# A change to a kernel

A Trainium2 kernel in Tile. Each change is traced through the code before it is run; then its result is given, and at the end why.

## The inputs

From the reference program:

~~~python
D_MODEL = 1024
BATCH = 1
SEQ = 256
DEPTH = 1
DEC_BATCH = 8
DEC_SEQ = 8
PAST_LEN = 1024
PAGE_SIZE = 128
N_HEADS = 16
HEAD_DIM = 64
KV_HEADS = 2
GROUP = N_HEADS // KV_HEADS
CMP_BLOCK = 32
CMP_STRIDE = 16
CMP_HIDDEN = 2 * HEAD_DIM
SEL_BLOCK = 64
N_SELECT = 16
N_LOCAL = 2
WINDOW = 512
Q_BLOCK = 128
KV_SLOTS = 4
D_INNER = D_MODEL
SSM_HEAD_DIM = 64
SSM_HEADS = D_INNER // SSM_HEAD_DIM
SSM_GROUPS = 4
HEADS_PER_GROUP = SSM_HEADS // SSM_GROUPS
D_STATE = 128
CONV_W = 4
CONV_DIM = D_INNER + 2 * SSM_GROUPS * D_STATE
SSD_CHUNK = 128
N_EXPERT_GROUPS = 4
EXPERTS_PER_GROUP = 8
N_EXPERTS = N_EXPERT_GROUPS * EXPERTS_PER_GROUP
TOP_K_IN_GROUP = 2
D_EXPERT = 512
EPS = 1e-6
IN_SPLITS = (N_HEADS * HEAD_DIM, 6 * KV_HEADS * HEAD_DIM, 3 * N_HEADS, D_INNER, CONV_DIM, SSM_HEADS, 2 * D_MODEL)
D_IN_PROJ = N_HEADS * HEAD_DIM + 6 * KV_HEADS * HEAD_DIM + 3 * N_HEADS + D_INNER + CONV_DIM + SSM_HEADS + 2 * D_MODEL
kernel_name = 'hybrid_nsa_mamba2_hmoe_step'
~~~

## The kernel

This version passes the check below. Parts that the changes do not touch are left out, as marked.

~~~python
import math
import numpy as np
from contextlib import ExitStack, nullcontext
import concourse.bass as bass
import concourse.tile as tile
from concourse import mybir
from concourse._compat import with_exitstack
F32 = mybir.dt.float32
F32R = mybir.dt.float32r
BF16 = mybir.dt.bfloat16
I32 = mybir.dt.int32
U32 = mybir.dt.uint32
AF = mybir.ActivationFunctionType
OP = mybir.AluOpType
AX = mybir.AxisListType
PSUM = bass.MemoryType.PSUM
NEG = -1.0e30
EPS = 1e-6
WARM = (10, 4, 20, 4, 4)
SSD_ORDER = (1, 0, 0, 1, 0, 1, 0)
ATT_ORDER = (0, 1, 0, 1, 1, 0)
RING_AHEAD = (1, 2, 1, 1, 3, 5, 0)
RATES = (6, 3, 1.1, 1)
RING_SLOTS = (8, 5, 2, 2, 1)
T = 320
NP = 256
SLOTS = 64
BIGROW = 100000.0
def _slopes():
    return np.exp2(-8.0 * np.arange(1, 17, dtype=np.float32) / 16).astype(np.float32)
def _consts():
    i = np.arange(128)
    j = np.arange(64)
    blk = j // 8
    t = j % 8
    parts = {}
    def put(d, name, a):
        a = np.asarray(a, np.float32)
        full = np.zeros((128, a.shape[1]), np.float32)
        full[:a.shape[0]] = a
        d[name] = full
    A, B = {}, {}
    put(A, "ident", np.eye(128))
    put(A, "iota1", np.tile(np.arange(1, 65), (128, 1)))
    put(A, "iota0", np.tile(np.arange(32), (128, 1)))
    put(A, "g4321", np.tile(np.array([4, 3, 2, 1]), (128, 1)))
    put(A, "p64x4", (i % 64)[:, None] * 4)
    put(A, "U", i[:, None] <= i[None, :])
    put(A, "LS", i[:, None] > i[None, :])
    same = blk[:, None] == blk[None, :]
    put(A, "U8", same & (j[:, None] <= j[None, :]))
    put(A, "bsel", blk[:, None] == np.arange(8)[None, :])
    put(A, "bs4", (i % 32 // 8)[:, None] == np.arange(4)[None, :])
    put(A, "L8", same & (j[:, None] > j[None, :]))
    put(A, "bd64", np.kron(np.eye(2), np.ones((64, 64))) / 64.0)
    row = np.arange(128)
    rb, rt = row // 32, row % 32
    u8p = np.zeros((64, 2, 128))
    for h in range(2):
        for r in range(128):
            if rt[r] < 8:
                u8p[:, h, r] = (blk == h * 4 + rb[r]) & (t <= rt[r])
    put(A, "u8p", u8p.reshape(64, 256))
    put(A, "tsel", (t[:, None] == np.arange(8)[None, :]))
    s2 = _slopes().reshape(2, 8)
    put(A, "isl", 1.0 / s2[(i // 64)])
    put(A, "nsl", np.tile(np.repeat(-s2.T[:, :, None], 2, 2).reshape(1, 32), (128, 1)))
    put(A, "psl", np.tile(s2.T.reshape(1, 16), (128, 1)))
# ... lines 69 to 87 left out
    put(B, "jid", np.tile(np.arange(16), (128, 1)))
# ... lines 89 to 110 left out
    ca = np.concatenate(list(A.values()), 1)
    cb = np.concatenate(list(B.values()), 1)
    return ca, offs[0], cb, offs[1]
def _bcast(ap, n, off, pattern):
    return bass.AP(tensor=ap.tensor, offset=ap.offset + off, ap=[[0, n]] + pattern)
def _drive(main, fill=(), rate=1.0):
# ... lines 117 to 122 left out
    while any(alive[:len(main)]):
        order = sorted((k for k in range(len(streams)) if alive[k]), key=lambda k: vt[k])
        for k in order:
            if cond[k] is not None:
# ... lines 127 to 133 left out
            except StopIteration:
                alive[k] = False
                break
            if callable(c):
# ... lines 138 to 143 left out
class _Body:
    def __init__(s, ctx, tc, I, O, ca_off, cb_off, stop=None, dbg=None):
        s.ctx, s.tc, s.nc, s.I, s.O = ctx, tc, tc.nc, I, O
        s.ao, s.bo = ca_off, cb_off
        s.stop = stop
        s.dbg = dbg or {}
        s.flags = set()
        s.n = 0
    def pool(s, name, bufs=1, side="left", space=None):
        kw = dict(name=name, bufs=bufs, reuse_waits="tile")
        if space is not None:
            kw["space"] = space
        else:
            kw["side"] = side
        return s.tc.alloc_tile_pool(**kw)
    def dump(s, name, ap):
        if name in s.dbg:
            s.nc.sync.dma_start(s.dbg[name], ap)
    def ca(s, name, rows=128):
        o, n = s.ao[name]
        if o < s.na:
            return s.cA[:rows, o:o + n]
        return s.cA2[:rows, o - s.na:o - s.na + n]
    def cb(s, name, rows=128):
        o, n = s.bo[name]
        return s.cB[:rows, o:o + n]
    def ps_set(s, **bufs):
        if s.psx is not None:
            s.psx.release()
        s.pb = bufs
        s.psx = s.pool("psx", space=PSUM)
    def ps(s, tag, shape, dt=F32):
        s.n += 1
        if tag == "mm" and tag not in s.pb:
            return s.psm.tile(shape, dt, name=f"{tag}{s.n}", tag=tag, bufs=2)
        return s.psx.tile(shape, dt, name=f"{tag}{s.n}", tag=tag, bufs=s.pb[tag])
    def tl(s, pool, shape, dt, tag, bufs=1):
        s.n += 1
        return pool.tile(shape, dt, name=f"{tag}_{s.n}", tag=tag, bufs=bufs)
    def mm(s, out, lhsT, rhs, start, stop):
        return s.nc.tensor.matmul(out, lhsT, rhs, start=start, stop=stop, skip_group_check=True)
    def warm(s, n, after=None, tag="tp"):
        if n:
            i = s.ca("ident")
            p = s.ps(tag, [128, 128])
            with s.tc.issue_after(after.ins) if after is not None else nullcontext():
                for _ in range(n):
                    s.mm(p, i, i, True, True)
    def tr(s, out, in_, k=128):
        return s.nc.tensor.transpose(out, in_, s.ca("ident")[:k, :k])
    def setup(s):
# ... lines 195 to 208 left out
        s.pd = s.tc.alloc_tile_pool(name="pd", bufs=1, space=bass.MemoryType.DRAM)
# ... lines 210 to 227 left out
    def setup2(s):
# ... lines 229 to 264 left out
        s.sng = c[:, 80:88]
        s.pe = c[:, 88:120].rearrange("p (k f) -> p k f", k=2)
        s.n2 = s.tl(s.pc, [128, 8], F32, "n2")
        nc.gpsimd.tensor_copy(s.n2, c[:, 120:128])
# ... lines 269 to 282 left out
    def sgather(s, b):
        return s.gather(b, 1, s.pB, 1) if b % 3 == 2 else s.gather(b, 1, s.praw, 2)
    def gather(s, b, half, pool, bufs, tag="raw"):
        tab = s.I["cache_kv"].rearrange("l a t (h s) g d -> (l a t h) (s g d)", h=2)
        c = s.tl(pool, [128, 4, 2, 256], F32, tag, bufs=bufs)
        for t in range(4):
            for j in range(2):
                s.nc.gpsimd.indirect_dma_start(
                    out=c[:, t, j], out_offset=None, in_=tab,
                    in_offset=bass.IndirectOffsetOnAxis(ap=s.idx[:, j * 2 + half, b * 4 + t:b * 4 + t + 1], axis=0))
        return c
    def rms_small(s, ss, out, n, scale, keep=lambda a: a):
        nc = s.nc
        keep(nc.scalar.activation(out, ss, AF.Ln, bias=s.eps[:n], scale=scale))
        return keep(nc.scalar.activation(out, out, AF.Exp, scale=-0.5))
    def split(s, hi, lo, src, scale=None):
        nc = s.nc
        if scale is None:
            s.last_split = [nc.scalar.activation(hi, src, AF.Copy),
                            nc.vector.tensor_tensor(lo, src, hi.bitcast(F32), op=OP.subtract)]
        else:
            nc.scalar.activation(hi, src, AF.Copy, scale=scale)
            nc.vector.scalar_tensor_tensor(lo, src, scale, hi.bitcast(F32), op0=OP.mult, op1=OP.subtract)
# ... lines 306 to 311 left out
        def norm(i, n):
            scr = s.tl(s.pst, [128, 1024], F32, "xscr", bufs=3)
            keep(nc.scalar.activation(scr[:n], s.xt[:n, i], AF.Square, accum_out=ss[:n, i:i + 1]))
            s.rms_small(ss[:n, i:i + 1], ss[:n, 4 + i:5 + i], n, 1.0 / 1024, keep)
            keep(nc.vector.scalar_tensor_tensor(scr[:n], s.xt[:n, i], ss[:n, 4 + i:5 + i], s.n1[:n], op0=OP.mult, op1=OP.mult))
            return scr
        def cols(i, n, scr):
            for h in range(2):
                p = s.ps("tp", [128, 4, 128])
                for k in range(4):
                    kk = h * 4 + k
                    tr = s.tr(p[:, k, :n], scr[:n, kk * 128:(kk + 1) * 128], n)
                hi, lo = (x[:, 4 * h:4 * h + 4, i * 128:i * 128 + n] for x in (s.xh, s.xl))
                a = keep(nc.scalar.activation(hi, p[:, :, :n], AF.Copy))
                b = keep(nc.vector.tensor_tensor(lo, p[:, :, :n], hi.bitcast(F32), op=OP.subtract))
            return tr, a, b
# ... lines 328 to 336 left out
    def proj(s, groups, then=None):
        pool = s.pw
        wts = {}
        def load(g):
            if g < len(groups):
                w = s.tl(pool, [128, 8, 256], F32, "w", bufs=2)
                groups[g][0](w)
                wts[g] = w
        def split(q):
            g, view, m, post, x = q
            whl = s.tl(pool, [128, 2, 8, 128], F32R, "whl", bufs=2)
            hi, lo = whl[:, 0], whl[:, 1]
            src = view(wts[g])
            if len(src.shape) == 4:
                a = src.shape[2]
                s.split(hi.rearrange("p k (a c) -> p k a c", a=a), lo.rearrange("p k (a c) -> p k a c", a=a), src)
            else:
                s.split(hi[:, :, :m], lo[:, :, :m], src)
            return hi, lo
        tiles = [(g, v, m, p, x) for g, (l, ts, x) in enumerate(groups) for v, m, p in ts]
# ... lines 357 to 363 left out
        for i, (g, v, m, post, x) in enumerate(tiles):
# ... lines 365 to 375 left out
            for k in range(8):
                s.mm(p[:m], hi[:, k, :m], xh[:, k], k == 0, False)
                s.mm(p[:m], hi[:, k, :m], xl[:, k], False, False)
                s.mm(p[:m], lo[:, k, :m], xh[:, k], False, k == 7)
            post(p)
            yield 3300
    def wload(s, c0, n=256):
        def f(w):
            s.nc.sync.dma_start(w[:, :, :n], s.I["w_in"][0, :, c0:c0 + n].rearrange("(k p) c -> p k c", p=128))
        return f
    def rstd_wide(s, ms, out):
        nc = s.nc
        nc.scalar.activation(out, ms, AF.Ln, bias=s.eps, scale=1.0)
        s.last_rstd = nc.scalar.activation(out, out, AF.Exp, scale=-0.5)
    def norm_rr(s, dst, ps):
        nc = s.nc
        sq = s.tl(s.pst, [128, T], F32, "sq", bufs=2)
        nc.scalar.activation(sq, ps, AF.Square)
        nc.vector.tensor_copy(dst, ps)
        p2 = s.ps("tp", [128, T])
        s.mm(p2, s.ca("bd64"), sq, True, True)
        rr = s.tl(s.pst, [128, T], F32, "rr", bufs=2)
        s.rstd_wide(p2, rr)
        return rr
    def ph_a(s):
# ... lines 401 to 416 left out
        I, O = s.I, s.O
        def post_kv(j):
            def f(p):
# ... lines 420 to 429 left out
                else:
                    t = s.kvT[:, j]
                    nc.vector.tensor_copy(t, p)
                pt = s.ps("tp", [128, 3, 128])
                for i in range(3):
                    n = 128 if i < 2 else 64
                    s.tr(pt[:n, i], t[:, i * 128:i * 128 + n])
                nc.scalar.copy(kvtok[:, 0:2, j * 128:(j + 1) * 128], pt[:, 0:2])
                nc.scalar.copy(kvtok[:64, 2, j * 128:(j + 1) * 128], pt[:64, 2])
                if j in (3, 5):
                    nc.vector.tensor_copy(s.vp[:, :, j // 4], pt[:, 0:2])
                if j == 5:
                    p2 = s.ps("tp", [128, 128])
# ... lines 443 to 451 left out
            def f(p):
                t = s.tl(s.pst, [128, T], F32, "qt", bufs=2)
                rr = s.norm_rr(t, p)
                nc.vector.scalar_tensor_tensor(s.qT[:, r], t[:, 0:256], s.qgs[:, r:r + 1], rr[:, 0:256], op0=OP.mult, op1=OP.mult)
                if r == 4:
                    s.late = s.last_rstd.ins
                for g in range(2):
                    u = slice(g * 64, (g + 1) * 64)
                    nc.vector.scalar_tensor_tensor(s.qbd[u, :, g, r], t[u, 256:320].rearrange("p (b t) -> p b t", t=8),
                                                   s.qg[u], rr[u, 256:320].rearrange("p (b t) -> p b t", t=8),
                                                   op0=OP.mult, op1=OP.mult)
            return f
        groups = []
        for j in range(3):
            groups.append((s.wload(1024 + j * 256),
                           [(lambda w, u=u: w[:, :, u * 128:(u + 1) * 128], 128, post_kv(2 * j + u)) for u in range(2)], None))
        def load_ag(w):
            nc.sync.dma_start(w[:, :, 0:48], I["w_in"][0, :, 1792:1840].rearrange("(k p) c -> p k c", p=128))
            nc.sync.dma_start(w[:, :, 48:64], I["w_in"][0, :, 4912:4928].rearrange("(k p) c -> p k c", p=128))
        groups.append((load_ag, [(lambda w: w[:, :, 0:64], 64, s.post_ag)], None))
        for j in range(4):
            def load_q(w, j=j):
# ... lines 474 to 482 left out
                for g in range(2):
                    nc.sync.dma_start(
                        w[:, :, g * 128:(g + 1) * 128],
                        I["w_in"][0, :, g * 512 + j * 128:g * 512 + j * 128 + 128].rearrange("(k p) c -> p k c", p=128))
            groups.append((load_q, [(lambda w, u=u: w.rearrange("p k (g c) -> p k g c", g=2)[:, :, :, u * 64:(u + 1) * 64],
                                     128, post_q(2 * j + u)) for u in range(2)], None))
        yield from s.proj(groups)
    def post_ag(s, p):
        nc = s.nc
        ag = s.tl(s.pst, [64, T], F32, "agT")
        nc.vector.tensor_copy(ag, p[:64])
        pt = s.ps("tp", [128, 3, 64])
        for i in range(3):
            n = 128 if i < 2 else 64
            s.tr(pt[:n, i], ag[:, i * 128:i * 128 + n], 64)
        raw = s.tl(s.pst, [128, 3, 64], F32, "agraw")
        nc.vector.memset(raw[:, 2], 0.0)
        nc.vector.tensor_copy(raw[:, 0:2], pt[:, 0:2])
        nc.vector.tensor_copy(raw[:64, 2], pt[:64, 2])
        g = s.gtok
        nc.scalar.activation(g, raw[:, :, 0:48], AF.Exp, scale=-1.0)
# ... lines 504 to 531 left out
    def ph_cmp_setup(s):
        nc = s.nc
        P = s.pB = s.pool("pBc", side="right")
# ... lines 535 to 543 left out
        def w1_split(kv):
            for h in range(2):
                u = slice(h * 8, h * 8 + 8)
                s.split(s.w1h[:, kv, u], s.w1l[:, kv, u], w1[kv][:, u])
# ... lines 548 to 555 left out
    def chtile(s):
        s.chn += 1
        p, t = ((s.pB, "ch"), (s.pga, "ga"), (s.pah, "ah"))[s.chn % 3]
        return s.tl(p, [128, 2, 4, 300], F32R, t)
    def ph_b_setup(s):
        nc = s.nc
        P = s.pB = s.pool("pB", side="right")
# ... lines 563 to 570 left out
        R = [slice(g * 64, (g + 1) * 64) for g in range(2)]
# ... lines 572 to 577 left out
    def q2_parts(s, a, b):
        R = [slice(g * 64, (g + 1) * 64) for g in range(2)]
        for g in range(2):
            q = s.qT[R[g], a:b]
            hi = s.q2[R[g], g, a:b]
            s.nc.scalar.activation(hi, q, AF.Copy)
            s.nc.gpsimd.tensor_tensor(s.q2[R[1 - g], g, a:b], q, hi.bitcast(F32), op=OP.subtract)
    def gelu2(s, x, n):
        nc = s.nc
        t = s.tl(s.pB, [128, 292], F32, "gt", bufs=2)[:, :n]
        nc.scalar.activation(t, x, AF.Square)
        nc.vector.scalar_tensor_tensor(t, t, 1.0 / 0.044715, x, op0=OP.add, op1=OP.mult)
        nc.scalar.activation(t, t, AF.Tanh, scale=0.044715 * float(np.sqrt(2.0 / np.pi)))
        nc.vector.scalar_tensor_tensor(x, t, 1.0, x, op0=OP.add, op1=OP.mult)
    def cgather(s, b):
        return s.gather(b, 0, s.pah, 1, "al") if b % 3 == 2 else s.gather(b, 0, s.praw, 2)
    def st_cmp(s):
        nc = s.nc
        P = s.pB
# ... lines 597 to 600 left out
        for kv in range(2):
            for g in range(2):
                v = s.kvT[g * 64:(g + 1) * 64, kv, 0:256].rearrange("p (c e j) -> p j e c", e=8, j=2)
                nc.gpsimd.tensor_copy(pc[0:64, kv, :, g * 18:g * 18 + 16], v[:, 0])
                nc.gpsimd.tensor_copy(pc[64:128, kv, :, g * 18:g * 18 + 16], v[:, 1])
            nc.gpsimd.tensor_copy(pc[:, kv, :, 16], s.pe[:, kv, 0:8])
            nc.gpsimd.tensor_copy(pc[:, kv, :, 17], s.pe[:, kv, 8:16])
        for pr in range(4):
# ... lines 609 to 695 left out
    def recip_gate(s, out, sums, gate):
        nc = s.nc
        nc.vector.tensor_scalar(sums, sums, 1e-30, None, op0=OP.max)
        nc.vector.reciprocal(sums, sums)
        if gate is not None:
            nc.vector.tensor_tensor(out, sums, gate, op=OP.mult)
    def ttr(s, out, psum, bias, mx):
        s.nc.vector.tensor_tensor_reduce(out=out, in0=psum, in1=bias, scale=1.0, scalar=-3.0e38, op0=OP.add, op1=OP.max,
                                         accum_out=mx)
    def ph_b2_setup(s):
        nc = s.nc
        P = s.pB
        nb = s.bo["Dp"][0]
        s.cB = s.tl(P, [128, nb], F32, "cB")
        nc.sync.dma_start(s.cB, s.I["cB"][:, 0:nb])
        s.expb = s.tl(P, [32, 1024], BF16, "expb")
        exf = s.tl(P, [32, 1024], F32, "P", bufs=2)
        o, n = s.bo["expand"]
        nc.sync.dma_start(exf, s.I["cB"][0:32, o:o + n])
        nc.gpsimd.tensor_copy(s.expb, exf)
    def ldw(s, b):
        w = s.tl(s.pB, [128, 4, 256], F32, "wraw", bufs=3)
        s.nc.sync.dma_start(w, s.I["cache_win_kv"][0, b].rearrange("(p j) k g d -> p j (k g d)", j=4))
        return w
    def st_att(s):
        nc = s.nc
        P_ = s.pB
        sraw = s.sraw
        wraw = {b: s.ldw(b) for b in range(2)}
        def one(b):
# ... lines 726 to 729 left out
            KT = s.tl(P_, [128, 8, 128], F32, "KT", bufs=2)
# ... lines 731 to 743 left out
            P = s.tl(P_, [128, 1664], F32, "P", bufs=2)
# ... lines 745 to 747 left out
            pa = s.ps("at", [128, 192])
# ... lines 749 to 759 left out
            pw = s.ps("at", [128, 512])
# ... lines 761 to 786 left out
            def ptb(srcs):
                p = s.ps("tp", [128, 4, 128])
                for u, x in enumerate(srcs):
                    s.tr(p[:, u], x)
                t = s.tl(P_, [128, 4, 128], F32, "PT", bufs=8)
                (nc.scalar.copy if len(PTs) % 2 else nc.vector.tensor_copy)(t[:, :len(srcs)], p[:, :len(srcs)])
                PTs.append(t)
                return t
            for hh in range(2):
                p = s.ps("at", [128, 512])
# ... lines 797 to 830 left out
        def step(b):
            if 0 <= b < 8:
                return next(gens.setdefault(b, one(b)))
            return 0
# ... lines 835 to 837 left out
    def st_prompt(s):
        nc = s.nc
        P_ = s.pB
# ... lines 841 to 844 left out
        KC = s.KC.rearrange("p g n -> p (g n)")
        for qt in range(2):
            p = s.ps("at", [128, 512])
# ... lines 848 to 877 left out
        def probs(r, qt):
            nk = 128 * (qt + 1)
            P = s.tl(P_, [128, 1024], F32, "PP", bufs=3)
            mx = s.tl(P_, [128, 3, 4], F32, "pmx", bufs=3)
            def scores(p, g):
                for i in range(2):
                    s.mm(p, s.q2[:, g, r, qt * 128:(qt + 1) * 128], s.K2[:, i, g, :, 0:nk], i == 0, i == 1)
            def blk(br, g):
                o = (br * 2 + g) * nk
                return P[:, o:o + nk]
            if qt == 0:
                p = s.ps("at", [128, 2, 2, 128])
# ... lines 890 to 895 left out
                    pp.append(s.ps("at", [128, 2, 256]))
# ... lines 897 to 907 left out
        def norm(r, qt, P, mx, blk):
            s.recip_gate(None, mx[:, 2], None)
            nc.vector.tensor_tensor(mx[:, 1].rearrange("p (g c) -> p g c", g=2),
                                    mx[:, 2].rearrange("p (g c) -> p g c", g=2), gp[:, qt, :, r, 1:3], op=OP.mult)
            nk = 128 * (qt + 1)
            w = P[:, 2 * nk:4 * nk].rearrange("p (g k) -> p g k", g=2)
            nc.gpsimd.tensor_tensor(w, w, mx[:, 1].rearrange("p (g c) -> p g c", g=2)[:, :, 1:2].to_broadcast([128, 2, nk]), op=OP.mult)
            for g in range(2):
                nc.vector.tensor_scalar(blk(0, g), blk(0, g), mx[:, 1, g * 2:g * 2 + 1], None, op0=OP.mult)
        def out(r, qt, P, *_):
            PT = []
# ... lines 919 to 960 left out
    def st_fill(s):
        nc = s.nc
        P = s.pcv
# ... lines 964 to 1007 left out
        def post_z(m):
            def post(p):
                th = s.tl(P, [128, 348], F32, "raw", bufs=2)
                nc.scalar.activation(th[:, :T], p, AF.Tanh, scale=0.5)
                z = s.tl(P, [128, T], F32, "ut", bufs=2)
                nc.vector.scalar_tensor_tensor(z, th[:, :T], 1.0, p, op0=OP.add, op1=OP.mult)
                late()
                nc.sync.dma_start(s.zd[m // 2][m % 2], z)
                if m == 7:
                    s.flags.add("conv")
            return post
# ... lines 1019 to 1028 left out
        def then():
            s.osp = [s.split_out(0)]
        yield from s.proj(groups, then)
    def ph_c_setup(s):
        nc = s.nc
        s.pG = s.pool("pG")
        s.gm = s.tl(s.pG, [128, 8, T], F32, "gm")
        P = s.pc_ = s.pool("pC", side="right")
        s.uf = s.tl(P, [128, 16 * T + 24], F32, "u")
        s.u = s.uf[:, 0:16 * T].rearrange("p (f t) -> p f t", t=T)
        nc.gpsimd.memset(s.uf[:, 16 * T:], 0.0)
        for k in (2, 3, 0, 1):
            nc.scalar.dma_start(s.u[:, 4 * k:4 * k + 4], s.ud[k].rearrange("f p t -> p f t"))
    def st_ssd(s):
        nc = s.nc
        P = s.pc_
        NT = (128, 128, 64)
        Um = (s.ca("U"), s.ca("U"), s.ca("U8", 64))
        def k2(n):
            return s.tl(P, [128, 4, 128], F32, "k2", bufs=8)[:n]
# ... lines 1049 to 1058 left out
        LS = s.ca("LS")
# ... lines 1060 to 1097 left out
            p2 = s.ps("at", [128, 4, 128])
# ... lines 1099 to 1106 left out
        def ldh(b):
            if b < 8:
                h0[b] = s.tl(P, [128, 8, 128], F32, "h0", bufs=5)
                nc.gpsimd.dma_start(h0[b], s.I["state_ssm"][0, b].rearrange("(m q) p n -> (q p) m n", q=2))
# ... lines 1111 to 1113 left out
        def xgd(k, c, o, n):
            t = s.tl(P, [128, 256], F32, "xgd", bufs=2)
            nh = n // 64
            nc.vector.tensor_tensor(t[:, :n].rearrange("p (a b) -> p a b", b=64),
                                    xg[:, c, o:o + n].rearrange("p (a b) -> p a b", b=64),
                                    dec[:, k, o // 64:o // 64 + nh, None].to_broadcast([128, nh, 64]), op=OP.mult)
            return t
# ... lines 1121 to 1140 left out
            p = s.ps("at", [128, 2, 256])
# ... lines 1142 to 1147 left out
        for h in range(2):
            p = s.ps("at", [128, 4, 128])
            for k in range(4):
                m = h * 4 + k
                s.mm(p[:, k], xgd(3, 0, m * 128, 128)[:, :128], Bt[:, 0, m // 2], True, False)
                s.mm(p[:, k], xgd(1, 1, m * 128, 128)[:, :128], Bt[:, 1, m // 2], False, True)
            nc.scalar.copy(hp[:, h * 4:h * 4 + 4], p)
            yield 1750
        nc.sync.dma_start(s.O["ssm_prompt"].rearrange("(m q) p n -> (q p) m n", q=2), hp)
        yd = X4[0][:64].bitcast(F32)
        for b in range(8):
            h = h0[b]
            if b % 4 == 0:
                py = [s.ps("py", [128, 512]) for _ in range(2)]
            hT = []
            for q in range(2):
                p = s.ps("at", [128, 4, 128])
                for k in range(4):
                    s.tr(p[:, k], h[:, q * 4 + k])
                hT.append(k2(128))
                nc.scalar.copy(hT[q], p)
            yield 850
            bb = b % 4
            for g in range(4):
                o = (12 + g) * T + 256 + 8 * b
                s.mm(py[g // 2][bb * 32:bb * 32 + 32, (g % 2) * 256:(g % 2) * 256 + 256], s.uf[:, o:o + 32],
                     hT[g // 2][:, 2 * (g % 2):2 * (g % 2) + 2].rearrange("p a b -> p (a b)"), True, True)
            if b % 2 == 0:
                Bb = [k2(128).bitcast(F32R).rearrange("p (a b) n -> p a b n", b=2) for _ in range(2)]
# ... lines 1177 to 1203 left out
        def grp(g):
# ... lines 1205 to 1208 left out
                p = s.ps("at", [128, 4, 128])
# ... lines 1210 to 1221 left out
                    p = s.ps("at", [128, 4, 128])
# ... lines 1223 to 1229 left out
            for k in range(2):
# ... lines 1231 to 1233 left out
                py = s.ps("at", [128, T])
                for c in range(3):
# ... lines 1236 to 1240 left out
                    if c == 1:
                        for q in range(2):
                            h = m * 2 + q
                            s.mm(py[q * 64:(q + 1) * 64, sl], h1T[:, h], Cs[:, 2 * k + q], False, True)
                    if c == 2:
                        s.mm(py[:, sl], yd[:, m * 128:(m + 1) * 128], s.ca("ident")[:64, :64], False, True)
                y = s.tl(P, [128, T], F32, "yg", bufs=2)
                nc.vector.scalar_tensor_tensor(y, s.u[:, m], s.dsk[:, m:m + 1], py, op0=OP.mult, op1=OP.add)
# ... lines 1249 to 1257 left out
            rr = yg[1][1]
            yield lambda: "gates" in s.flags
            if g == 0:
                s.tc.keep_in_program_order(nc.scalar.preload_act_table_set("natural_log_exp_and_others"))
# ... lines 1262 to 1278 left out
    def ring_setup(s):
        s.NR = RING_SLOTS
        s.rtag = ("wr0", "wr1", "w", "whl", "wr2")
        s.rp = []
        s.rtile = {}
        s.rn = 0
        s.rseq = [(e, p) for e in range(2) for p in range(4)]
        for e in range(2, 32, 2):
            for a in range(2):
                s.rseq += [(e + a, p) for p in range(4)] + [(e - 2 + b, 4 + a) for b in range(2)]
        s.rseq += [(30 + b, 4 + a) for a in range(2) for b in range(2)]
        s.rpos = {x: i for i, x in enumerate(s.rseq)}
    def ring_pool(s, side):
        s.rp.append(s.pool(f"ring{len(s.rp)}", side=side))
    def ld(s, out, in_):
        s.tc.keep_in_program_order(s.nc.sync.dma_start(out, in_))
# ... lines 1295 to 1314 left out
                    def cols(e, v, a, n):
                        for h in range(2):
                            s.ld(v[:, h, :, a:a + n], d[0, e, h * 256:(h + 1) * 256, o + a:o + a + n].rearrange("(p k) d -> p k d", k=2))
# ... lines 1318 to 1325 left out
    def merge(s):
        nc = s.nc
        def gate(dst, f):
            def post(p):
                nc.scalar.activation(getattr(s, dst)[:, f], p, AF.Tanh, scale=0.5)
                if dst == "gm" and f == 7:
                    s.flags.add("gates")
            if f == 0:
                post.cond = lambda: hasattr(s, dst)
            return post
        def fin_a(f):
            def post(p):
                nc.vector.scalar_tensor_tensor(s.ga[:, f], s.ga[:, f], 1.0, p, op0=OP.add, op1=OP.mult)
            return post
        def lba(j):
            def g(w):
                src = s.I["w_branch_attn"][0, :, j * 256:(j + 1) * 256].rearrange("(g r d) n -> g d r n", g=2, r=8)
                for q in range(2):
                    nc.sync.dma_start(w[q * 64:(q + 1) * 64], src[q])
            return g
        def two(mk, j):
            return [(lambda w, u=u: w[:, :, u * 128:(u + 1) * 128], 128, mk(2 * j + u)) for u in range(2)]
        groups = [(s.wload(4928 + j * 256), two(lambda f: gate("ga", f), j), None) for j in range(4)]
        groups += [(s.wload(5952 + j * 256), two(lambda f: gate("gm", f), j), None) for j in range(4)]
        groups += [(lba(j), two(fin_a, j), lambda: (s.ah, s.al)) for j in range(4)]
        return groups
    def load_out(s, n, w):
        s.ld(w, s.I["w_out"][0, :, n * 256:(n + 1) * 256].rearrange("(k p) c -> p k c", p=128))
        if s.rn + RING_AHEAD[n + 2] <= (s.NR[0] if n < 2 else s.NR[0] + s.NR[1]):
            s.ring_load(RING_AHEAD[n + 2])
        s.wts.append(w)
    def split_out(s, j):
        n, h = divmod(j, 2)
        whl = s.tl(s.pw, [128, 2, 8, 128], F32R, "whl", bufs=2)
        hi, lo = whl[:, 0], whl[:, 1]
        s.split(hi, lo, s.wts[n][:, :, h * 128:(h + 1) * 128])
        return hi, lo
    def branch(s):
        nc = s.nc
        def fin_m(f):
            def post(p):
                m = s.gm[:, f]
                nc.vector.scalar_tensor_tensor(m, m, 1.0, p, op0=OP.add, op1=OP.mult)
                nc.vector.tensor_tensor(m, m, s.ga[:, f], op=OP.add)
                s.split(s.ah[:, f], s.al[:, f], m, scale=0.5)
            if f == 0:
                post.cond = lambda: "ssd" in s.flags
            return post
        def lbs(j):
            def g(w):
                s.ld(w, s.I["w_branch_ssm"][0, :, j * 256:(j + 1) * 256].rearrange("(k p) n -> p k n", p=128))
                if j >= 2:
                    s.ring_load(RING_AHEAD[j - 2])
            return g
        groups = [(lbs(j), [(lambda w, u=u: w[:, :, u * 128:(u + 1) * 128], 128, fin_m(2 * j + u)) for u in range(2)], None)
                  for j in range(4)]
        return groups
    def ph_e(s, fill):
        nc = s.nc
        s.ring_setup()
        P = s.pH = s.pool("pH", side="right")
# ... lines 1387 to 1409 left out
        NT = (128, 128, 64)
        pl = [s.ps("lg", [128, 36]) for _ in range(3)]
        def late(f, hT):
            cs = slice(f * 128, (f + 1) * 128)
            p = s.ps("tp", [128, 3, 128])
            for i in range(3):
                s.tr(p[:, i], hT[:, i * 128:(i + 1) * 128])
            for i in range(3):
                r = s.mm(pl[i], hT[:, i * 128:(i + 1) * 128], wr[:, f], f == 0, f == 7)
            if f == 7:
                s.warm(WARM[2], r)
# ... lines 1421 to 1431 left out
        def pairs(x, sl, f):
            return x[:, sl, f // 2 * 256:f // 2 * 256 + 256].rearrange("p i (k j) -> p i k j", k=2)[:, :, :, f % 2 * 64:f % 2 * 64 + 64]
        MT = ((slice(0, 2), 128), (slice(2, 3), 64))
        last = None
        for f in range(8):
# ... lines 1437 to 1446 left out
            for i, m in enumerate(NT):
                s.tr(xT[:, i * 128:i * 128 + m], ht[:m, i, f * 128:(f + 1) * 128], m)
            hT = s.tl(pO, [128, 384], F32, "hT", bufs=2)
            nc.scalar.copy(hT[:, 0:T], xT)
            for k in range(8):
                s.mm(p, hi[:, k], s.ah[:, k], k == 0, False)
                s.mm(p, hi[:, k], s.al[:, k], False, False)
                s.mm(p, lo[:, k], s.ah[:, k], False, k == 7)
                if k == 2 and last is not None:
                    late(*last)
            nc.vector.tensor_tensor(hT[:, T:384], p[:, 256:T], hT[:, 256:T], op=OP.add)
            nc.vector.tensor_tensor(hT[:, 0:T], p, hT[:, 0:T], op=OP.add)
            last = f, hT
        p, cs = late(*last)
        s.rs = s.tl(P, [128, 3, 3], F32, "rs")
# ... lines 1462 to 1477 left out
        for p in (pO, s.pah):
            p.release()
        s.ring_pool("left")
        s.ring_load(s.NR[3] + s.NR[4])
    def ph_r(s):
        nc = s.nc
        s.pX = s.pool("pX", side="right")
        P = s.pX
# ... lines 1486 to 1516 left out
        for i in range(3):
            for k in range(i):
                s.mm(pr[:, i], ob, s.sel[:, k], k == 0, False)
            for u, m in ((slice(0, 128), 128),) if i < 2 else ((slice(0, 64), 64), (slice(64, 128), 64)):
                c = s.mm(pr[u, i], s.ub[:m, :m], s.sel[:m, i], i == 0, True)
# ... lines 1522 to 1525 left out
    def ph_r2(s, oh1, oh2, v8):
        nc = s.nc
        P = s.pX
# ... lines 1529 to 1550 left out
    def ph_moe(s, oh1, oh2, v8, last):
        nc = s.nc
        P = s.pX
        NT = (128, 128, 64)
        X, OH = {}, {}
        keep = s.tc.keep_in_program_order
        def mm(*a):
            return keep(s.mm(*a))
        def tr(*a):
            return keep(s.tr(*a))
        def onehot(gi):
            e0 = 4 * gi
            oh = s.tl(P, [128, 3, 4, 64], F32R, "oh")
            for i in range(3):
                nc.vector.tensor_tensor(oh[:, i], s.ca("iota1")[:, None, :].to_broadcast([128, 4, 64]),
                                        s.posn[:, i, e0:e0 + 4, None].to_broadcast([128, 4, 64]), op=OP.is_equal)
            for a in (0, 2):
                OH[e0 + a] = oh[:, :, a:a + 2]
            return oh
        def gather(gi, oh, h):
            x = s.tl(P, [128, 2, 4, 64], F32, "xeT", bufs=4)
            for a in range(4):
                X[(4 * gi + a, h)] = x[:, :, a]
            p = s.ps("tp", [128, 2, 256])
            for k in range(2):
                kk = h * 2 + k
                for i in range(3):
                    o = oh[:, i].rearrange("p a b -> p (a b)")
                    mm(p[:, k], s.hh[:, i, kk * 128:(kk + 1) * 128], o, i == 0, i == 2)
                    if i < 2:
                        mm(p[:, k], s.hl[:, i, kk * 128:(kk + 1) * 128], o, False, False)
            for k in range(2):
                kk = h * 2 + k
                o = x[:, k].rearrange("p a b -> p (a b)")
                if k:
                    nc.scalar.activation(o, p[:, k], AF.Copy, scale=s.n2g[:, kk:kk + 1])
                else:
                    nc.vector.tensor_scalar(o, p[:, k], s.n2g[:, kk:kk + 1], None, op0=OP.mult)
        def back(e):
            oh = OH[e]
            p = s.ps("tp", [128, 392])
            o = [oh[:, i].bitcast(F32).rearrange("p a b -> p (a b)") for i in range(3)]
            for i in range(3):
                tr(p[:, i * 128:(i + 1) * 128], o[i])
            for i in range(3):
                mm(p[:, 384:387], o[i], s.cr[:, i, e // 2], i == 0, i == 2)
            t = s.tl(P, [128, T], F32R, "ohT", bufs=2)
            cb = s.tl(P, [128, 3], F32, "cb", bufs=2)
            nc.scalar.activation(t, p[:, 0:T], AF.Copy)
            for a in range(2):
                u = slice(a * 64, (a + 1) * 64)
                nc.vector.tensor_copy(cb[u, 0:1], p[u, 384 + a:385 + a])
                for fh in range(2):
                    nc.vector.tensor_copy(cb[fh * 64:(fh + 1) * 64, 1 + a:2 + a], p[u, 386:387])
            return t, cb
        def gu(e, hrs, between=()):
            p = s.ps("mm", [128, 2, 256])
            for q in range(4):
                w = s.rtile[s.rpos[(e, q)]]
                for k in range(2):
                    for fh in range(2):
                        s.last = mm(p[fh * 64:(fh + 1) * 64], X[(e, q)][:, k], w[:, :, k, fh * 256:(fh + 1) * 256],
                                    q == 0 and k == 0, q == 3 and k == 1)
                s.ring_load()
                if q < 3 and q in between:
                    between[q]()
            hrs = hrs()
            h = s.tl(P, [128, 256], F32, "eth")
            hv = h.rearrange("p (k j) -> p k j", k=2)
            g, u = (p[:, i].rearrange("p (j k) -> p k j", k=2) for i in range(2))
            nc.scalar.activation(hv, g, AF.Tanh, scale=hrs)
            nc.vector.scalar_tensor_tensor(hv, hv, 1.0, g, op0=OP.add, op1=OP.mult)
            nc.vector.scalar_tensor_tensor(hv, hv, hrs, u, op0=OP.mult, op1=OP.mult)
            if 3 in between:
                between[3]()
            return h
        def turn(h):
            p = s.ps("tp", [128, 2, 128])
            for q in range(2):
                tr(p[:, q], h[:, q * 128:(q + 1) * 128])
            hT = s.tl(P, [128, 2, 128], F32, "ehT", bufs=3)
            nc.vector.tensor_copy(hT, p)
            return hT
        def product(po, e, hT, fh, w, k0, cs):
            for fq in range(2):
                for a in range(2):
                    mm(po[a * 64:(a + 1) * 64], hT[a][:, fq, fh * 64:(fh + 1) * 64], w[a][:, fq, cs], k0 and fq == 0, not k0 and fq == 1)
        def down(e, hT, fh, po):
            w = [s.rtile[s.rpos[(e + a, 4 + fh)]] for a in range(2)]
            for dh in range(2):
                product(po[dh], e, hT, fh, w, fh == 0, slice(dh * 512, dh * 512 + 512))
            s.ring_load(2)
        def banks():
            return [s.ps("po", [128, 512]) for _ in range(2)]
        def parts(e, po, cb, o, c):
            oh = s.tl(P, [128, 512], F32R, "ohi", bufs=2)[:, :c]
            ol = s.tl(P, [128, 512], F32R, "olo", bufs=2)[:, :c]
            s.split(oh, ol, po, scale=cb)
            return e, oh, ol, slice(o, o + c), c
        def last_down(e, hT, cb, dh, o, c):
            w = [s.rtile[s.rpos[(e + a, 4 + dh)]] for a in range(2)]
            po = s.ps("po", [128, 512])[:, :c]
            for fh in range(2):
                product(po, e, hT, fh, [x[:, fh] for x in w], fh == 0, slice(o, o + c))
            return parts(e, po, cb, dh * 512 + o, c)
        def scatter(t, i, e, oh, ol, cs, c):
            m = NT[i]
            ps = s.ps("sc", [128, 512])[:, :c]
            l = t[:, i * 128:i * 128 + m]
            mm(ps[:m], l, oh, True, False)
            mm(ps[:m], l, ol, False, True)
            y = s.ht[:m, i, cs]
            nc.vector.tensor_tensor(y, ps[:m], y, op=OP.add)
            if e == 30:
                (nc.scalar if i == 1 else nc.sync).dma_start(s.O["y"][i * 128:i * 128 + m, cs], y)
        oh = onehot(0)
        gather(0, oh, 0)
        with s.tc.issue_after(last.ins):
            s.ph_r2(oh1, oh2, v8)
        prev, left, h = None, None, None
        def scatters(t, part):
            for i in range(3):
                scatter(t, i, *part)
        for e in range(0, 32, 2):
            first = prev is None
            st = {}
            def a0():
                if first:
                    gather(0, s.oh, 1)
                elif e % 4 == 0:
                    gather(e // 4, s.oh, 3)
                if left is not None:
                    scatters(left[0], left[1])
            def a1():
                if first:
                    gather(0, s.oh, 2)
                else:
                    if left is not None:
                        scatters(left[0], left[2])
                    st["b"] = back(e)
            def a2():
                if first:
                    gather(0, s.oh, 3)
                    st["b"] = back(e)
                else:
                    prev[1].append(turn(h))
            s.oh = oh
            hA = gu(e, lambda: st["b"][1][:, 1:2], {0: a0, 1: a1, 2: a2})
            if first:
                s.ph_overflow_flag()
            t, cb = st["b"]
            if not first:
                pe, phT, pt, pcb = prev
                po = banks()
                down(pe, phT, 0, po)
            nxt = e % 4 == 2 and e < 30
            if nxt:
                oh = onehot(e // 4 + 1)
            def b(q):
                def f():
                    if q == 1:
                        st["hT"] = turn(hA)
                    if nxt:
                        gather(e // 4 + 1, oh, q - 1)
                return f
            hB = gu(e + 1, lambda: cb[:, 2:3], {1: b(1), 2: b(2), 3: b(3)})
            if not first:
                down(pe, phT, 1, po)
                left = (pt, *(parts(pe, po[dh], pcb[:, 0:1], dh * 512, 512) for dh in range(2)))
            prev, h = (e, [st["hT"]], t, cb), hB
        pe, phT, pt, pcb = prev
        phT.append(turn(h))
        s0 = last_down(pe, phT, pcb[:, 0:1], 0, 0, 512)
        scatters(left[0], left[1])
        scatters(left[0], left[2])
        s1 = last_down(pe, phT, pcb[:, 0:1], 1, 0, 256)
        scatters(pt, s0)
        s2 = last_down(pe, phT, pcb[:, 0:1], 1, 256, 256)
        scatters(pt, s1)
        scatters(pt, s2)
    def ph_overflow_flag(s):
        nc = s.nc
        P = s.pX
        s.covf = s.tl(s.pH, [128, 3, 32], F32, "covf")
        nc.vector.tensor_scalar(s.covf, s.posn, float(SLOTS + 1), None, op0=OP.is_ge)
        fl = s.tl(P, [128, 4], F32, "fl")
        nc.vector.tensor_reduce(fl[:, 0:1], s.covf, axis=AX.XY, op=OP.add)
        nc.vector.memset(fl[:, 1:2], 1.0)
        nc.vector.tensor_tensor(s.covf, s.covf, s.comb, op=OP.mult)
        p = s.ps("tp", [1, 1])
        s.mm(p, fl[:, 0:1], fl[:, 1:2], True, True)
        fi = s.tl(P, [1, 1], I32, "fi")
        nc.vector.tensor_copy(fi, p)
        s.novf = nc.values_load(fi[0:1, 0:1], min_val=0, max_val=3 * T)
    def ph_overflow(s):
        nc, tc = s.nc, s.tc
        with tc.If(s.novf > 0):
            V = s.pool("pV")
            nT = s.tl(V, [128, 8, T], F32, "nT")
            for i in range(3):
                m = 128 if i < 2 else 64
                g = s.tl(V, [128, 1024], F32, "vg")
                if i < 2:
                    nc.vector.tensor_tensor(g, s.hh[:, i], s.hl[:, i], op=OP.add)
                else:
                    nc.vector.tensor_copy(g[:64], s.hh[64:, 2].bitcast(F32))
                    nc.vector.tensor_tensor(g[:64], s.hh[:64, 2].bitcast(F32), g[:64], op=OP.add)
                nc.vector.tensor_scalar(g[:m], g[:m], s.rs[:m, 1, i:i + 1], None, op0=OP.mult)
                for k in range(0, 8, 4):
                    p = s.ps("tp", [128, 4, 128])
                    for j in range(4):
                        s.tr(p[:, j, :m], g[:m, (k + j) * 128:(k + j + 1) * 128], m)
                    for j in range(4):
                        nc.vector.tensor_scalar(nT[:, k + j, i * 128:i * 128 + m], p[:, j, :m], s.n2g[:, k + j:k + j + 1], None,
                                                op0=OP.mult)
            acc = s.tl(V, [128, 3, 1024], F32, "acc")
            nc.vector.memset(acc, 0.0)
            with tc.For_i(0, 32, 1) as e:
                def weights(nm):
                    w = s.tl(V, [128, 4096], F32, "vw", bufs=2)
                    k = 4 if nm == "w_exp_down" else 8
                    v = w.rearrange("p (k f) -> p k f", k=k)
                    src = s.I[nm][0, bass.ds(e, 1)]
                    if k == 8:
                        for q in range(4):
                            nc.sync.dma_start(v[:, 2 * q:2 * q + 2], src[:, q * 256:(q + 1) * 256].rearrange("o (p k) f -> p (o k) f", k=2))
                    else:
                        nc.sync.dma_start(v, src.rearrange("o (k p) f -> p (o k) f", p=128))
                    return v
# ... lines 1780 to 1783 left out
                for i in range(3):
                    m = 128 if i < 2 else 64
                    sl = slice(i * 128, i * 128 + m)
                    pg, pu = s.ps("po", [128, 512]), s.ps("po", [128, 512])
                    for p, w in ((pg, wg), (pu, wu)):
                        for k in range(8):
# ... lines 1790 to 1798 left out
                for i in range(3):
                    m = 128 if i < 2 else 64
                    p = s.ps("tp", [128, 4, 128])
                    for k in range(4):
                        s.tr(p[:, k, :m], hs[i][:m, k * 128:(k + 1) * 128], m)
                    hT = s.tl(V, [128, 4, 128], F32, "vhT")
                    nc.vector.tensor_copy(hT[:, :, :m], p[:, :, :m])
                    for d in range(2):
                        po = s.ps("mm", [128, 512])
                        for k in range(4):
                            s.mm(po[:m], hT[:, k, :m], wd[:, k, d * 512:(d + 1) * 512], k == 0, k == 3)
                        a = acc[:m, i, d * 512:(d + 1) * 512]
                        nc.vector.tensor_tensor(a, po[:m], a, op=OP.add)
            yv = s.O["y"]
            nc.gpsimd.dma_start(yv[0:256].rearrange("(i p) d -> p i d", p=128), acc[:, 0:2], accum_op=OP.add)
# ... lines 1814 to 1816 left out
def hybrid_step(ctx, tc, I, O, ca_off, cb_off, stop=None, dbg=None):
# ... lines 1818 to 1839 left out
    s.al = s.tl(s.pah, [128, 8, T], F32R, "al")
    _drive([s.st_prompt()], [fill], RATES[3])
    s.pB.release()
    s.pq.release()
    s.pB = s.pool("pB2", side="right")
    s.ph_b2_setup()
    _drive([s.st_att()], [fill], RATES[1])
    while "conv" not in s.flags:
        next(fill)
    s.pB.release()
    s.praw.release()
    s.ps2.release()
    s.pcv.release()
    s.ps_set(tp=2, at=2, py=2)
    s.ph_c_setup()
    _drive([s.st_ssd()], [fill], RATES[2])
    s.pc_.release()
    s.pc2.release()
    s.ps_set(tp=3, lg=3)
    s.ph_e(fill)
    s.psx.release()
    s.psm.release()
    s.psx = None
    s.ps_set(mm=1, tp=2, po=2, sc=3)
    s.ph_moe(*s.ph_r())
    for p in (s.rp[2], s.pw, s.pX, s.rp[1], s.rp[0]):
        p.release()
    s.ph_overflow()
    for p in (s.pH, s.pd, s.psx, s.pc):
        p.release()
_IN = ["x_prompt", "x_sample", "cache_kv", "cache_win_kv", "state_conv", "state_ssm", "page_table", "norm1", "w_in",
       "q_norm", "k_norm", "cmp_pe", "cmp_w1", "cmp_w2", "conv_w", "conv_b", "dt_bias", "a_log", "d_skip", "ssm_norm",
       "w_branch_attn", "w_branch_ssm", "w_out", "norm2", "w_router_group", "b_router_group", "w_router_expert",
       "b_router_expert", "w_exp_gate", "w_exp_up", "w_exp_down"]
_OUT = {"y": (T, 1024), "kv_prompt": (256, 512), "win_prompt": (256, 256), "conv_prompt": (3, 2048),
        "ssm_prompt": (16, 64, 128), "kv_sample": (64, 512), "win_sample": (8, 512, 256), "conv_sample": (8, 3, 2048),
        "ssm_sample": (8, 16, 64, 128)}
def kernel(**inputs):
    import concourse.bacc as _bacc
    import concourse.tile as _tile
    from concourse.bass_utils import run_bass_kernel_spmd as _run
    ca, ao, cb, bo = _consts()
    nc = _bacc.Bacc("TRN2", target_bir_lowering=False, num_devices=1)
    arrays = {f"in_{n}": np.ascontiguousarray(inputs[n]) for n in _IN}
    arrays["in_cA"], arrays["in_cB"] = ca, cb
    I = {n[3:]: nc.dram_tensor(n, a.shape, mybir.dt.from_np(a.dtype), kind="ExternalInput").ap() for n, a in arrays.items()}
    O = {n: nc.dram_tensor(f"out_{n}", sh, F32, kind="ExternalOutput").ap() for n, sh in _OUT.items()}
    with _tile.TileContext(nc) as tc:
        hybrid_step(tc, I, O, ao, bo)
    r = _run(nc, [arrays], core_ids=[0]).results[0]
    o = {n: r[f"out_{n}"] for n in _OUT}
    return (o["y"][:NP].reshape(1, 256, 1024), o["y"][NP:].reshape(8, 8, 1024),
            o["kv_prompt"].reshape(1, 1, 256, 4, 2, 64), o["win_prompt"].reshape(1, 1, 256, 2, 2, 64),
            o["conv_prompt"].reshape(1, 1, 3, 2048), o["ssm_prompt"].reshape(1, 1, 16, 64, 128),
            o["kv_sample"].reshape(1, 8, 8, 4, 2, 64), o["win_sample"].reshape(1, 8, 512, 2, 2, 64),
            o["conv_sample"].reshape(1, 8, 3, 2048), o["ssm_sample"].reshape(1, 8, 16, 64, 128))
~~~

## The check

Each version is built for the chip and then run in the instruction-level simulator with its race detector on. The run must end, and the outputs must be finite and agree with the reference within bounds. A version can fail by a data race, a semaphore race, a deadlock, NaN or inf, wrong values, a read of memory that it has not written, or a refusal by the build. The simulator fills memory that was never written with NaN and refuses most reads of bytes that still belong to an earlier tile. Tile gives a tile its slot at its first write; tiles of one tag take their slots in the order in which the code first writes them, while other ready work may be reordered; a deadlock over slots is found when the kernel is built. The race detector takes semaphore waits and drains, with what follows from them, as order. Queue order serves between TensorE's matmuls and transposes, except in the row-tile case below; on another engine it does not order a compute instruction's write after an earlier compute instruction's read, whatever the distance. It also counts as data races, when nothing orders them, two engines on one PSUM bank and 32-partition quadrant, reads included; two matmuls from different row tiles of one tiling mode into one bank and quadrant; and two Pool instructions in which different Q7 cores both read or both write the same 16 partitions, the cores being counted from each operand's start partition. A wait on an engine's compute instruction covers its earlier compute instructions. Most reads of SBUF or PSUM bytes last written under another tensor's name are refused, padding included.

## Change 1, to the kernel above

~~~diff
--- before.py
+++ after.py
@@ -21,7 +21,7 @@
 ATT_ORDER = (0, 1, 0, 1, 1, 0)
 RING_AHEAD = (1, 2, 1, 1, 3, 5, 0)
 RATES = (6, 3, 1.1, 1)
-RING_SLOTS = (8, 5, 2, 2, 1)
+RING_SLOTS = (8, 5, 2, 2, 3)
 T = 320
 NP = 256
 SLOTS = 64
@@ -1643,16 +1643,16 @@
         def banks():
             return [s.ps("po", [128, 512]) for _ in range(2)]
         def parts(e, po, cb, o, c):
-            oh = s.tl(P, [128, 512], F32R, "ohi", bufs=2)[:, :c]
-            ol = s.tl(P, [128, 512], F32R, "olo", bufs=2)[:, :c]
+            oh = s.tl(P, [128, 512], F32R, "ohi")[:, :c]
+            ol = s.tl(P, [128, 512], F32R, "olo")[:, :c]
             s.split(oh, ol, po, scale=cb)
             return e, oh, ol, slice(o, o + c), c
-        def last_down(e, hT, cb, dh, o, c):
+        def last_down(e, hT, dh, o, c):
             w = [s.rtile[s.rpos[(e + a, 4 + dh)]] for a in range(2)]
             po = s.ps("po", [128, 512])[:, :c]
             for fh in range(2):
                 product(po, e, hT, fh, [x[:, fh] for x in w], fh == 0, slice(o, o + c))
-            return parts(e, po, cb, dh * 512 + o, c)
+            return po
         def scatter(t, i, e, oh, ol, cs, c):
             m = NT[i]
             ps = s.ps("sc", [128, 512])[:, :c]
@@ -1686,7 +1686,7 @@
                     gather(0, s.oh, 2)
                 else:
                     if left is not None:
-                        scatters(left[0], left[2])
+                        scatters(left[0], left[2](1))
                     st["b"] = back(e)
             def a2():
                 if first:
@@ -1716,18 +1716,23 @@
             hB = gu(e + 1, lambda: cb[:, 2:3], {1: b(1), 2: b(2), 3: b(3)})
             if not first:
                 down(pe, phT, 1, po)
-                left = (pt, *(parts(pe, po[dh], pcb[:, 0:1], dh * 512, 512) for dh in range(2)))
+                left = pt, lambda dh, a=(pe, po, pcb): parts(a[0], a[1][dh], a[2][:, 0:1], dh * 512, 512)
+                left = left[0], left[1](0), left[1]
             prev, h = (e, [st["hT"]], t, cb), hB
         pe, phT, pt, pcb = prev
         phT.append(turn(h))
-        s0 = last_down(pe, phT, pcb[:, 0:1], 0, 0, 512)
         scatters(left[0], left[1])
-        scatters(left[0], left[2])
-        s1 = last_down(pe, phT, pcb[:, 0:1], 1, 0, 256)
+        s1 = left[2](1)
+        cb = pcb[:, 0:1]
+        po = last_down(pe, phT, 0, 0, 512)
+        scatters(left[0], s1)
+        s0 = parts(pe, po, cb, 0, 512)
+        po = last_down(pe, phT, 1, 0, 256)
         scatters(pt, s0)
-        s2 = last_down(pe, phT, pcb[:, 0:1], 1, 256, 256)
+        s1 = parts(pe, po, cb, 512, 256)
+        po = last_down(pe, phT, 1, 256, 256)
         scatters(pt, s1)
-        scatters(pt, s2)
+        scatters(pt, parts(pe, po, cb, 768, 256))
     def ph_overflow_flag(s):
         nc = s.nc
         P = s.pX
@@ -1879,7 +1884,7 @@
     import concourse.tile as _tile
     from concourse.bass_utils import run_bass_kernel_spmd as _run
     ca, ao, cb, bo = _consts()
-    nc = _bacc.Bacc("TRN2", target_bir_lowering=False, num_devices=1)
+    nc = _bacc.Bacc("TRN2", target_bir_lowering=False, num_devices=1, dynamic_dma_scratch_size=4096)
     arrays = {f"in_{n}": np.ascontiguousarray(inputs[n]) for n in _IN}
     arrays["in_cA"], arrays["in_cB"] = ca, cb
     I = {n[3:]: nc.dram_tensor(n, a.shape, mybir.dt.from_np(a.dtype), kind="ExternalInput").ap() for n, a in arrays.items()}
~~~

### Trace

1. The diff, hunk by hunk.
- Hunk 1: `RING_SLOTS` last entry goes from 1 to 3. This is `s.NR[4]`, which pairs with tag "wr2". `s.ring_load(s.NR[3] + s.NR[4])` goes from 3 to 5 loads.
- Hunk 2: SBUF tags "ohi" and "olo" in pool pX go from bufs=2 to bufs=1. `last_down` loses `cb` and returns the PSUM tile `po` unsplit.
- Hunk 3: `a1` now calls `left[2](1)`, so the dh=1 split moves into the next trip. It reads "po" (2 slots) and "cb" (2 slots).
- Hunk 4: `left` holds the dh=0 parts and a lambda. The tail is reordered.
- Hunk 5: `dynamic_dma_scratch_size=4096` is passed to `Bacc`.

2. Python values. `left = pt, lambda dh, a=(pe, po, pcb): ...` binds pe, po and pcb as defaults at creation. The next line gives `left[1]` = parts(0) and `left[2]` = the lambda. `a0` uses `left[1]` as a parts tuple, and `a1` calls `left[2](1)`. In the tail `cb = pcb[:, 0:1]` rebinds `cb`; the closure `lambda: cb[:, 2:3]` was already consumed inside `gu`. The column offsets are 0 (512 wide), 512 (256 wide) and 768 (256 wide), equal to the old `dh * 512 + o` for (0,0), (1,0) and (1,256).

3. One slot each for "ohi" and "olo" in the loop. Does a write need a slot whose readers depend on that write?
- Trip e=0: `left` is None and no parts are made.
- Trip e=2: at the end parts(0, dh0) writes ohi#1 and olo#1.
- Trip e=4: `a0` runs the six scatter matmuls that read #1. `a1` then writes #2 from po[1] and scatters it.
- End of trip e=4: #3 is written, after the readers of #2.
- Trip e=30 follows the same pattern for pair 26, then writes dh0 of pair 28.

The matmuls are kept in program order through `keep`. Every reader of tile n is traced before the writer of tile n+1, so the single slot is free when it is asked for.

4. Tag "cb", bufs=2, now has a later read. cb(e) is written in `back(e)`: in `a2` for e=0, and in `a1` afterwards. cb(0) takes slot 0, cb(2) slot 1, and cb(4) needs slot 0. The new last read of cb(0) is `s.split(oh, ol, po, scale=cb)` inside `left[2](1)` in `a1` of trip 4. The line order there is `scatters(left[0], left[2](1))` and then `st["b"] = back(e)`. The read precedes the allocation, and the split depends only on po[1] and the free ohi/olo slots. "ohT" (bufs=2) has the same shape of lifetime: t(0) is read by that same `scatters` before `back(4)` writes t(4). Neither tag forms a cycle.

5. PSUM tag "po", 2 slots from `s.ps_set(mm=1, tp=2, po=2, sc=3)`, 8 banks in all and unchanged. `banks()` in trip 2 takes both slots. po[0] is read at the end of trip 2, and po[1] in `a1` of trip 4. The next `banks()` comes after `hA = gu(e, ...)` in trip 4, so after both reads. `split` reads po on ScalarE and then on VectorE. The VectorE instruction `scalar_tensor_tensor(lo, src, scale, hi.bitcast(F32), ...)` reads `hi`, so it waits on the ScalarE copy and the two engines are never on the bank together. It has one PSUM input, which the Trainium skill, page "PSUM — Partial Sum Buffer", gives as the limit.

6. The tail, slot by slot. Call the po slots A and B; both hold pair 28.
- `scatters(left[0], left[1])` reads dh0 of pair 28. Slot A was already split in the loop.
- `s1 = left[2](1)` writes the next ohi/olo and frees B.
- `last_down(.., 0, 0, 512)` takes A. Its matmuls use neither ohi nor olo.
- `scatters(left[0], s1)` reads s1; then `s0 = parts(...)` takes the slot and frees A.
- `last_down(.., 1, 0, 256)` takes B; `scatters(pt, s0)` follows; then s1 is split from B.
- `last_down(.., 1, 256, 256)` takes A; `scatters(pt, s1)` follows; the final parts are split and scattered.

No more than two po tiles are live at once, and each ohi/olo write follows its predecessor's readers. With c=256 only `[:, :c]` is written and only that view is read, so no stale bytes of the 512-wide slot are touched.

7. The output store. `if e == 30:` sends `y = s.ht[:m, i, cs]` to `s.O["y"]`. Columns 0:512 get pair 28's addend in the first tail line, before `scatters(pt, s0)`. Columns 512:1024 get it from `scatters(left[0], s1)`, whose tuple carries e=28 and stores nothing, before the two 256-wide stores. Each column is stored once, after all 16 pairs are added.

8. The ring. The slot total goes from 8+5+2+2+1 = 18 to 20. The load at the end of `ph_e` grows by the same 2 through `s.NR[3] + s.NR[4]`. The condition in `load_out` uses only `NR[0]` and `NR[1]`, which are unchanged. `ring_load` is left out, so the mapping of loads to tags is not visible. In the printed lines the consumers index by `s.rpos`, which does not depend on the slot counts.

9. Space. `gu` reads `w[:, :, k, fh * 256:(fh + 1) * 256]` into a `[.., 2, 256]` output, which implies a tile of 2×2×512 elements. At 4 bytes that is 8192 bytes per partition; the dtype is in lines left out. Two more slots cost 16384 bytes.
- Saved by hunk 2: 2 × 512 × 4 = 4096 bytes.
- Saved by hunk 5: the Trainium skill, page "SBUF — State Buffer", gives a 16 KiB descriptor scratch, so 16384 − 4096 = 12288 bytes.
- Sum: 4096 + 12288 = 16384, equal to the growth.

The pool order differs: `s.ring_pool("left")` is created before pX, so the extra 4 KiB is taken while pX does not yet exist. At the peak in `ph_moe` the balance is zero. The full total cannot be formed.

10. The smaller scratch. Can a GpSimd-queue DMA outgrow it? The Trainium skill, page "Debugging Trainium Hangs", warns that too many descriptors for the carveout hang the Pool queue. A descriptor is 16 bytes, with 16 partitions per ring. At 4096 bytes that is 256 per partition, 4096 per direction.
- Each `indirect_dma_start` into `c[:, t, j]` moves 128 rows.
- `ldh` moves `[128, 8, 128]`, which is 1024 runs of 512 bytes, 64 per engine.
- The accumulating store in `ph_overflow` moves 256 rows of 4 KiB and runs only under `tc.If(s.novf > 0)`.

Each printed DMA fits within 256 per engine. Other GpSimd DMAs may stand in setup lines that are left out. How the builder treats this size, the Trainium skill does not say.

11. Weighing. The slot, PSUM and value traces of steps 2 to 7 close on printed lines, and the space balance of step 9 is exact. The riskiest new access is the delayed read of `po[1]` and `pcb` in `a1`. It is closed by `scatters(left[0], left[2](1))` standing before `back(e)` and before the next `banks()`. The remaining risk is a build refusal over space or descriptor scratch, then a hang on the smaller ring; no printed line makes either certain. The version is expected to pass.

Verdict before the run: it passes the check (chance of passing: 77 in 100).

### Result

The version passed the check.

## Why change 1 passed

A near version deadlocked:

~~~text
DeadlockException: Deadlock detected!
Tile ohi_1807_10578 (needed by I-10580, InstActivation from kernel.py::304) is waiting for a slot of tag 'ohi' of pool 'pX' (bufs=1); all of that tag's slots are held by ohi_1802_10562.
If the tiles on a line above must be live at the same time, raise bufs= for their tag or give some of them another tag.
  line 1888, in kernel: with _tile.TileContext(nc) as tc:
~~~

From that version to this one:

~~~diff
--- before.py
+++ after.py
@@ -1648,10 +1648,10 @@
             s.split(oh, ol, po, scale=cb)
             return e, oh, ol, slice(o, o + c), c
-        def last_down(e, hT, cb, dh, o, c):
+        def last_down(e, hT, dh, o, c):
             w = [s.rtile[s.rpos[(e + a, 4 + dh)]] for a in range(2)]
             po = s.ps("po", [128, 512])[:, :c]
             for fh in range(2):
                 product(po, e, hT, fh, [x[:, fh] for x in w], fh == 0, slice(o, o + c))
-            return parts(e, po, cb, dh * 512 + o, c)
+            return po
         def scatter(t, i, e, oh, ol, cs, c):
             m = NT[i]
@@ -1722,12 +1722,16 @@
         pe, phT, pt, pcb = prev
         phT.append(turn(h))
-        s0 = last_down(pe, phT, pcb[:, 0:1], 0, 0, 512)
         scatters(left[0], left[1])
-        scatters(left[0], left[2](1))
-        s1 = last_down(pe, phT, pcb[:, 0:1], 1, 0, 256)
+        s1 = left[2](1)
+        cb = pcb[:, 0:1]
+        po = last_down(pe, phT, 0, 0, 512)
+        scatters(left[0], s1)
+        s0 = parts(pe, po, cb, 0, 512)
+        po = last_down(pe, phT, 1, 0, 256)
         scatters(pt, s0)
-        s2 = last_down(pe, phT, pcb[:, 0:1], 1, 256, 256)
+        s1 = parts(pe, po, cb, 512, 256)
+        po = last_down(pe, phT, 1, 256, 256)
         scatters(pt, s1)
-        scatters(pt, s2)
+        scatters(pt, parts(pe, po, cb, 768, 256))
     def ph_overflow_flag(s):
         nc = s.nc
~~~

The riskiest part is the move of "ohi" and "olo" to one slot each. The rule comes from the message and Tile's slot handling: with bufs=1 a tile gets the slot only after every reader of the previous tile of that tag has finished, so those readers must not depend on the new tile.

The near version breaks this in the tail. `s0 = last_down(pe, phT, pcb[:, 0:1], 0, 0, 512)` still splits, so its ohi stands in the code ahead of the ohi of `left[2](1)`; it takes the slot once `scatters(left[0], left[1])` has read the loop's last ohi. Tiles of one tag are first written in code order, and the matmuls are kept in program order. The ohi of `left[2](1)` follows s0's, its scatters precede `scatters(pt, s0)`, and s0's tile is released only by `scatters(pt, s0)`. The message names such a wait: ohi_1807_10578 needs the slot held by ohi_1802_10562. These are likely the `left[2](1)` tile and the s0 tile. The build finds the cycle, so no program exists. In the original kernel both halves of pair 28 were split in the loop into the two slots of bufs=2, so s0 waited only for `scatters(left[0], left[1])`.

Here `last_down` ends in `return po`, and each `parts(...)` stands after the `scatters` of the previous part, for example `scatters(left[0], s1)` before `s0 = parts(pe, po, cb, 0, 512)`. One ohi/olo pair is live at a time. The 4096-byte descriptor scratch on a chip: not run.

The trace in hindsight. Step 6 decided it, with step 3: each ohi/olo write follows its predecessor's scatters.



Step 8 rested on the left-out `ring_load`. Step 9 inferred the 8192-byte slot without a printed dtype and assumed the argument shrinks the carveout; 4096 + 12288 = 16384 recounts. Step 10 left unseen GpSimd DMAs and the builder's handling open.

The result settles that the build finds space and that the simulated run ends with the smaller scratch. Descriptor overflow on a chip: not run.

To carry over. When a tag drops to bufs=1, follow the loop and its tail separately and check that no reader of one tile depends on the next tile of that tag, by data or by standing behind its readers in a kept order, above all where the readers are matmuls kept in program order.
